# A change to a kernel

A Trainium2 kernel in Tile for eight cores. Each change is traced through the code before it is run; then its result is given, and at the end why.

## The reference

~~~python
import jax, jax.numpy as jnp
from jax import lax
import numpy as np
D_MODEL = 1024
BATCH = 1
SEQ = 2048
DEPTH = 1
CONV_CH = D_MODEL // 2
CONV_K = 31
CONV_GROUPS = 8
POOL_CH = D_MODEL // 2
POOL_WINDOWS = (2, 4, 8, 16)
N_POOL_GROUPS = len(POOL_WINDOWS)
POOL_GROUP_CH = POOL_CH // N_POOL_GROUPS
POOL_GROUP_OUT = D_MODEL // N_POOL_GROUPS
N_BRANCH = 2
COL_A_VAL = CONV_CH
COL_A_GATE = 2 * CONV_CH
COL_POOL = 2 * CONV_CH + POOL_CH
COL_GATE_A = COL_POOL + D_MODEL
IN_COLS = COL_POOL + N_BRANCH * D_MODEL
D_FF = ((8 * D_MODEL // 3 + 127) // 128) * 128
FFN_K = 3
ALPHA = (2.0 * DEPTH) ** 0.25
BETA = (8.0 * DEPTH) ** -0.25
LN_EPS = 1e-5
N_MOD = 6
kernel_name = "hybrid_conformer_pool_deepnorm_adaln_block"
def layer_norm(x, g=None, b=None):
    xf = x.astype(jnp.float32)
    mu = jnp.mean(xf, axis=-1, keepdims=True)
    var = jnp.mean(jnp.square(xf - mu), axis=-1, keepdims=True)
    y = (xf - mu) * lax.rsqrt(var + LN_EPS)
    if g is not None:
        y = y * g.astype(jnp.float32) + b.astype(jnp.float32)
    return y.astype(x.dtype)
def causal_dwconv(x, w, b):
    k, ch = w.shape
    y = lax.conv_general_dilated(
        x, w[:, None, :].astype(x.dtype), window_strides=(1,),
        padding=[(k - 1, 0)], dimension_numbers=("NWC", "WIO", "NWC"),
        feature_group_count=ch)
    return y + b.astype(x.dtype)
def causal_multiscale_pool(u):
    bsz, s, _ = u.shape
    ug = u.reshape(bsz, s, N_POOL_GROUPS, POOL_GROUP_CH).astype(jnp.float32)
    cs = jnp.cumsum(ug, axis=1)
    pos = jnp.arange(s)
    outs = []
    for gi, w in enumerate(POOL_WINDOWS):
        c_g = cs[:, :, gi]
        lag = jnp.pad(c_g, ((0, 0), (w, 0), (0, 0)))[:, :s]
        cnt = jnp.minimum(pos + 1, w).astype(jnp.float32)[None, :, None]
        outs.append((c_g - lag) / cnt)
    pooled = jnp.stack(outs, axis=2)
    return (pooled - ug).astype(u.dtype)
def setup_float32(seed: int = 0) -> dict:
    key = jax.random.key(0)
    ks = jax.random.split(key, 24)
    f32 = jnp.float32
    L = DEPTH
    def nrm(k, shape, scale):
        return jax.random.normal(k, shape, f32) * scale
    def gain(k, shape):
        return 1.0 + 0.05 * jax.random.normal(k, shape, f32)
    return {
        "x": jax.random.normal(ks[0], (BATCH, SEQ, D_MODEL), f32),
        "c": jax.random.normal(ks[1], (BATCH, D_MODEL), f32),
        "w_ada": nrm(ks[2], (L, D_MODEL, N_MOD * D_MODEL), 0.5 * D_MODEL ** -0.5),
        "b_ada": nrm(ks[3], (L, N_MOD * D_MODEL), 0.02),
        "w_in": nrm(ks[4], (L, D_MODEL, IN_COLS), D_MODEL ** -0.5),
        "w_dw_a": nrm(ks[5], (L, CONV_K, CONV_CH), CONV_K ** -0.5),
        "b_dw_a": nrm(ks[6], (L, CONV_CH), 0.02),
        "ln_a_g": gain(ks[7], (L, CONV_CH)),
        "ln_a_b": nrm(ks[8], (L, CONV_CH), 0.02),
        "w_pw_a": nrm(ks[9], (L, CONV_CH, D_MODEL), BETA * CONV_CH ** -0.5),
        "w_pool": nrm(ks[10], (L, N_POOL_GROUPS, POOL_GROUP_CH, POOL_GROUP_OUT), BETA * POOL_GROUP_CH ** -0.5),
        "pool_scale": gain(ks[11], (L, D_MODEL)),
        "w_out": nrm(ks[12], (L, D_MODEL, D_MODEL), BETA * D_MODEL ** -0.5),
        "ln1_g": gain(ks[13], (L, D_MODEL)),
        "ln1_b": nrm(ks[14], (L, D_MODEL), 0.02),
        "w_up": nrm(ks[15], (L, D_MODEL, 2 * D_FF), BETA * D_MODEL ** -0.5),
        "w_dw_f": nrm(ks[16], (L, FFN_K, 2 * D_FF), FFN_K ** -0.5),
        "b_dw_f": nrm(ks[17], (L, 2 * D_FF), 0.02),
        "w_down": nrm(ks[18], (L, D_FF, D_MODEL), BETA * D_FF ** -0.5),
        "ln2_g": gain(ks[19], (L, D_MODEL)),
        "ln2_b": nrm(ks[20], (L, D_MODEL), 0.02),
    }
def reference_float32(x, c, w_ada, b_ada, w_in, w_dw_a, b_dw_a, ln_a_g, ln_a_b, w_pw_a,
              w_pool, pool_scale, w_out, ln1_g, ln1_b, w_up, w_dw_f, b_dw_f,
              w_down, ln2_g, ln2_b):
    bsz, s, _ = x.shape
    for l in range(DEPTH):
        mod = jax.nn.silu(c) @ w_ada[l] + b_ada[l]
        sh1, sc1, g1, sh2, sc2, g2 = jnp.split(mod, N_MOD, axis=-1)
        h = layer_norm(x) * (1.0 + sc1[:, None]) + sh1[:, None]
        proj = h @ w_in[l]
        a_val, a_gate, u_pool, gate_a, gate_b = jnp.split(
            proj, [COL_A_VAL, COL_A_GATE, COL_POOL, COL_GATE_A], axis=-1)
        ya = a_val * jax.nn.sigmoid(a_gate)
        ya = causal_dwconv(ya, w_dw_a[l], b_dw_a[l])
        ya = jax.nn.silu(layer_norm(ya, ln_a_g[l], ln_a_b[l]))
        ya = ya @ w_pw_a[l]
        pooled = causal_multiscale_pool(u_pool)
        yb = jnp.einsum("bsgc,gcd->bsgd", pooled, w_pool[l]).reshape(bsz, s, D_MODEL)
        yb = yb * pool_scale[l]
        merged = jax.nn.sigmoid(gate_a) * ya + jax.nn.sigmoid(gate_b) * yb
        mix = merged @ w_out[l]
        x = layer_norm(ALPHA * x + g1[:, None] * mix, ln1_g[l], ln1_b[l])
        h = layer_norm(x) * (1.0 + sc2[:, None]) + sh2[:, None]
        up = causal_dwconv(h @ w_up[l], w_dw_f[l], b_dw_f[l])
        v, gt = jnp.split(up, 2, axis=-1)
        f = (jax.nn.gelu(gt) * v) @ w_down[l]
        x = layer_norm(ALPHA * x + g2[:, None] * f, ln2_g[l], ln2_b[l])
    return x
_drawn_inputs = setup_float32
def setup_float32(seed=0):
    import zlib
    import numpy as np
    out = dict(_drawn_inputs(seed))
    spreads = {}
    factors = {'b_ada': 8.0,
     'b_dw_a': 8.0,
     'ln_a_g': 33.883,
     'ln_a_b': 64.0,
     'pool_scale': 24.919,
     'ln1_b': 2.865,
     'b_dw_f': 28.287,
     'ln2_b': 2.95}
    for name, (base, spread) in spreads.items():
        noise = np.random.default_rng([zlib.crc32(name.encode()), seed]).standard_normal(out[name].shape)
        drawn = base * np.exp(spread * noise) if base else spread * noise
        out[name] = __import__('jax').numpy.asarray(drawn.astype(out[name].dtype))
    for name, factor in factors.items():
        out[name] = (out[name] * factor).astype(out[name].dtype)
    return out
def setup_inputs():
    return {k: jnp.asarray(v).astype(jnp.bfloat16) for k, v in setup_float32(0).items()}
def reference(**inputs):
    out = reference_float32(**{k: v.astype(jnp.float32) for k, v in inputs.items()})
    return jax.tree.map(lambda v: v.astype(jnp.bfloat16), out)
~~~

## The kernel

This version passes the check below.

~~~python
import numpy as np
import ml_dtypes
from concourse.libnrt import ArmIdentity
from concourse.kernels.custom_comms.operand import get_peer_info
import concourse.bass as bass
import concourse.tile as tile
from concourse import mybir
BF = mybir.dt.bfloat16
F32 = mybir.dt.float32
AF = mybir.ActivationFunctionType
OP = mybir.AluOpType
ALPHA = 2.0 ** 0.25
EPS = 1e-5
NT = 256
HALO = 32
T = NT + HALO
NFF = 22
D = 1024
GROUPS = [list(range(8))]
BY_LOGICAL = {ArmIdentity(k, n=128).logical: ArmIdentity(k, n=128).pa for k in range(128)}
def input_shard_spec():
    return {"x": (None, ("core_a", "core_b", "hbm"), None)}
def consts():
    bf = ml_dtypes.bfloat16
    ident = np.eye(128, dtype=np.float32)
    i4 = np.zeros((128, 32), np.float32)
    for p in range(128):
        i4[p, p % 32] = 1
    esel = np.zeros((128, 32), np.float32)
    for s in range(4):
        for q in range(8):
            j = 30 - 4 * q - s
            if j >= 0:
                esel[j, s * 8 + q] = 0.5
    shared = np.concatenate([ident, i4, esel], axis=1).astype(bf)
    fid = np.zeros((128, 262), np.float32)
    for p in range(128):
        for m in range(128):
            fid[p, m] = p % 64 == m % 64
            fid[p, 128 + m] = p % 32 == m % 32
        fid[p, 256 + p // 64] = 1
        fid[p, 258 + p // 32] = 1
    per = np.zeros((8, 128, 1 + 2 + 64), np.float32)
    for r in range(8):
        per[r, :, 0] = 0.0 if r == 0 else 1.0
        if r > 0:
            for j in range(2):
                per[r, 2 * (r - 1) + j, 1 + j] = 1.0
        for gi, w in enumerate((2, 4, 8, 16)):
            for t in range(16):
                per[r, :, 3 + gi * 16 + t] = w / min(t + 1, w) if r == 0 else 1.0
    return shared, per, fid
def kernel(tc, ins, outs):
    nc = tc.nc
    out = outs[0]
    shared_np, per_np, fid_np = consts()
    shared_d = nc.inline_tensor(shared_np, name="c_shared")
    per_d = nc.inline_tensor(per_np, name="c_per")
    fid_d = nc.inline_tensor(fid_np, name="c_fid")
    x = ins["x"]
    SYNC = mybir.DependencyInfo(mybir.DependencyClass.Sync, mybir.DependencyReason.DATA)
    def after(later, earlier):
        tc.add_manual_dep(later.ins, earlier.ins.name, SYNC, reason="queue depth")
    with tc.sbuf_pool(name="w", bufs=10) as wp, tc.sbuf_pool(name="k", bufs=1) as kp, \
            tc.sbuf_pool(name="d", bufs=2) as dp, tc.sbuf_pool(name="b", bufs=2) as bp, tc.sbuf_pool(name="e", bufs=3) as ep, \
            tc.psum_pool(name="ps", bufs=8) as pp, tc.manual_schedule():
        def bank(shape, dt=F32, name="bank"):
            return pp.tile(shape, dt, tag="bank", name=name)
        c_sb = kp.tile([128, 8], BF, name="c_sb")
        nc.scalar.dma_start(out=c_sb[:], in_=ins["c"][0, :].rearrange("(p j) -> p j", j=8))
        csh = kp.tile([128, 192], BF, name="csh")
        nc.scalar.dma_start(out=csh[:], in_=shared_d[:, :])
        wdw = kp.tile([31, 512], BF, name="wdw")
        nc.scalar.dma_start(out=wdw[:], in_=ins["w_dw_a"][0])
        nc.scalar.preload_act_table_set("gelu_apprx_tanh_and_others")
        xt = kp.tile([128, 2, D], BF, name="xt")
        for i in range(2):
            nc.sync.dma_start(out=xt[:, i, :], in_=x[0, 128 * i:128 * i + 128, :])
        pid = nc.sync.partition_id()
        wa1 = kp.tile([128, 8, 256], BF, name="wa1")
        nc.sync.dma_start(out=wa1[:], in_=ins["w_ada"][0, :, bass.ds(pid * 256, 256)].rearrange("(p j) n -> p j n", j=8))
        ba = kp.tile([128, 6], BF, name="ba")
        nc.sync.dma_start(out=ba[:, 0:2], in_=ins["b_ada"][0, bass.ds(pid * 256, 256)].rearrange("(p b) -> p b", b=2))
        nc.sync.dma_start(out=ba[:, 2:6], in_=ins["b_ada"][0, bass.ds(2048 + pid * 512, 512)].rearrange("(p b) -> p b", b=4))
        ident = csh[:, 0:128]
        i4 = csh[:, 128:160]
        esel = csh[:, 160:192]
        mhalf = kp.tile([128, 4], F32, name="mhalf")
        nc.vector.memset(mhalf[:], -0.5)
        ones_b = kp.tile([128, 1], BF, name="ones_b")
        nc.vector.memset(ones_b[:], 1.0)
        th_c = kp.tile([128, 8], F32, name="th_c")
        nc.scalar.activation(th_c[:], c_sb[:], AF.Tanh, scale=0.5)
        sc_f = kp.tile([128, 8], F32, name="sc_f")
        nc.vector.scalar_tensor_tensor(sc_f[:], th_c[:], 1.0, c_sb[:], OP.add, OP.mult)
        sc = kp.tile([128, 8], BF, name="sc")
        nc.vector.tensor_scalar(sc[:], sc_f[:], 0.5, None, OP.mult)
        def stats(src, n, st, mv):
            for h in range(2):
                nc.vector.bn_stats(st[0:n, h, :], src[h])
            nc.vector.bn_aggr(mv, st[0:n].rearrange("p h f -> p (h f)"))
        st = kp.tile([128, 2, 2, 6], F32, name="st")
        mv = kp.tile([128, 2, 2], F32, name="mv")
        rs = kp.tile([128, 4], F32, name="rs")
        ve = kp.tile([128, 4], F32, name="ve")
        xh = kp.tile([128, 2, D], BF, name="xh", tag="xh")
        def xstats(i):
            n = 128
            stats([xt[0:n, i, 0:512], xt[0:n, i, 512:1024]], n, st[:, i], mv[0:n, i, :])
            nc.vector.tensor_scalar(ve[0:n, i:i + 1], mv[0:n, i, 1:2], EPS, None, OP.add)
        def xpow(i):
            n = 128
            nc.gpsimd.tensor_tensor(rs[0:n, i:i + 1], ve[0:n, i:i + 1], mhalf[0:n, 0:1], OP.pow)
        def xnorm(i):
            n = 128
            nc.vector.tensor_scalar(xh[0:n, i, :], xt[0:n, i, :], mv[0:n, i, 0:1], rs[0:n, i:i + 1], OP.subtract, OP.mult)
        def matvec(wa, nb, boff, name):
            ps = bank([128, nb], name=f"ps_{name}")
            wv_ = wa.rearrange("p j (m b) -> p j b m", b=nb)
            for b in range(nb):
                for j in range(8):
                    nc.tensor.matmul(ps[:, b:b + 1], wv_[:, j, b, :], sc[:, j:j + 1], start=j == 0, stop=j == 7)
            mine = kp.tile([128, nb], F32, name=f"mine_{name}")
            last = nc.vector.tensor_tensor(mine[:], ps[:], ba[:, boff:boff + nb], OP.add)
            return mine, last
        def gather(nb, name, work):
            every = kp.tile([128, 8, nb], F32, name=f"every_{name}")
            with tc.collective(replica_groups=GROUPS, shared_outs=[every[:]], sems=1) as cc:
                mine, last = work()
                inc = cc.remote_dma_broadcast_einops(every[:], mine[:], remote_sem=cc.sems[0], repeat="R p f -> S p R f")
                cc.wait_inc(cc.sems[0], inc, acquire=[every[:]])
            return every[:].rearrange("p r b -> p (r b)"), last
        def warm(n):
            ps = bank([128, 512], name="warm")
            for _ in range(n):
                nc.tensor.matmul(ps[:], ident, xt[:, 0, 0:512], start=True, stop=True)
        def conv_weights():
            psw = bank([128, 16, 8], name="psw")
            for s in range(4):
                for g in range(16):
                    nc.tensor.matmul(psw[32 * s:32 * s + 32, g, :], wdw[:, 32 * g:32 * g + 32], esel[0:31, 8 * s:8 * s + 8],
                                     start=True, stop=True, tile_position=(0, 32 * s), skip_group_check=True)
            wv = kp.tile([128, 16, 8], BF, name="wv")
            nc.scalar.copy(wv[:], psw[:])
            wd_t = bp.tile([128, 4096], BF, tag="big", name="wd")
            wd = wd_t[:].rearrange("p (g q c) -> p g q c", g=16, q=8)
            nc.gpsimd.tensor_tensor(wd.rearrange("p g q c -> p (g q) c"),
                                    i4.unsqueeze(1).broadcast_to([128, 128, 32]),
                                    wv[:].rearrange("p g q -> p (g q)").unsqueeze(2).broadcast_to([128, 128, 32]), OP.mult)
            return wd
        xv = xh[:].rearrange("p i (r c b) -> p i r b c", r=4, b=2)
        pxs = [bank([128, 2, NT], BF, name="ps_xT") for _ in range(4)]
        kord = (0, 2, 1, 3, 4, 6, 5, 7)
        def xT(i):
            for k in kord:
                nc.tensor.transpose(pxs[k // 2][:, k % 2, 128 * i:128 * i + 128], xv[:, i, k // 2, k % 2, :], ident)
        wds = []
        def first_work():
            warm(4)
            xstats(0)
            xpow(0)
            xstats(1)
            xpow(1)
            wds.append(conv_weights())
            xnorm(0)
            r = matvec(wa1[:], 2, 0, "m1")
            xnorm(1)
            xT(0)
            return r
        ev1, mine1_done = gather(2, "m1", first_work)
        wd = wds[0]
        xT(1)
        queue = []
        def stream(out_, in_, gate=None, depth=3):
            d = nc.sync.dma_start(out=out_, in_=in_)
            if gate is not None:
                after(d, gate)
            if len(queue) >= depth:
                after(d, queue[-depth])
            queue.append(d)
        def wpiece(name):
            return wp.tile([128, 4096], BF, tag="w", name=name)
        w_in = ins["w_in"][0].rearrange("(r p b) n -> p r b n", p=128, b=2)
        def kview(t, nk, n):
            return t.rearrange("p (k n) -> p k n", k=nk, n=n)
        wvg = []
        for i in range(2):
            t = wpiece(f"wvg{i}")
            tv = t[:].rearrange("p (h r b n) -> p h r b n", h=2, r=4, b=2)
            for h in range(2):
                for b in range(2):
                    stream(tv[:, h, :, b], w_in[:, :, b, 512 * h + 256 * i:512 * h + 256 * i + 256],
                           gate=mine1_done if len(queue) == 3 else None, depth=5)
            wvg.append(t[:].rearrange("p (h k n) -> p h k n", h=2, k=8))
        cper = kp.tile([128, 67], F32, name="cper")
        nc.sync.dma_start(out=cper[:], in_=per_d[bass.ds(pid, 1), :, :].rearrange("o p f -> (o p) f"))
        mask = cper[:, 0:1]
        wcol = {}
        for i, name in enumerate(("wp", "ga0", "ga1", "gb0", "gb1")):
            if i == 3:
                wa2 = wpiece("wa2")
                for q in range(4):
                    stream(wa2[:].rearrange("p (k n) -> p k n", k=8)[:, 2 * q:2 * q + 2],
                           ins["w_ada"][0, :, bass.ds(2048 + pid * 512, 512)].rearrange("(p j) n -> p j n", j=8)[:, 2 * q:2 * q + 2],
                           depth=4)
            t = wpiece(name)
            c0 = 1024 + 512 * i
            for b in range(2):
                for q in range(2):
                    stream(t[:].rearrange("p (r b n) -> p r b n", r=4, b=2)[:, 2 * q:2 * q + 2, b],
                           w_in[:, 2 * q:2 * q + 2, b, c0:c0 + 512], depth=4)
            wcol[name] = t[:].rearrange("p (k n) -> p k n", k=8)
            if i == 0:
                va = kp.tile([12, 128], BF, name="va")
                for q, n in enumerate(("b_dw_a", "ln_a_g", "ln_a_b")):
                    nc.sync.dma_start(out=va[4 * q:4 * q + 4, :], in_=ins[n][0].rearrange("(k p) -> k p", p=128))
        rows = {}
        def row(n):
            rows[n] = kp.tile([128, D], BF, name=f"row_{n}")
            nc.sync.dma_start(out=rows[n][:], in_=ins[n][0:1, :].partition_broadcast(128))
        wpool = kp.tile([128, 4, 256], BF, name="wpool")
        nc.sync.dma_start(out=wpool[:], in_=ins["w_pool"][0].rearrange("g c d -> c g d"))
        row("pool_scale")
        wo = []
        def load_wo(i):
            t = wpiece(f"wo{i}")
            stream(t[:].rearrange("p (k n) -> p k n", k=4),
                   ins["w_out"][0, 512 * i:512 * i + 512, :].rearrange("(k p) n -> p k n", p=128), depth=2)
            wo.append(t)
        load_wo(0)
        wpw = wpiece("wpw")
        stream(wpw[:].rearrange("p (k n) -> p k n", k=4), ins["w_pw_a"][0].rearrange("(k p) n -> p k n", p=128), depth=2)
        load_wo(1)
        row("ln1_g")
        row("ln1_b")
        vf = kp.tile([44, 4, 128], BF, name="vf")
        for j in range(3):
            nc.sync.dma_start(out=vf[:, j, :], in_=ins["w_dw_f"][0, j].rearrange("(k p) -> k p", p=128))
        nc.sync.dma_start(out=vf[:, 3, :], in_=ins["b_dw_f"][0].rearrange("(k p) -> k p", p=128))
        wup, wdn = [], []
        w_up = ins["w_up"][0].rearrange("(r p b) n -> p r b n", p=128, b=4)
        def load_up(i):
            t = wpiece(f"wup{i}")
            tv = t[:].rearrange("p (h r b n) -> p h r b n", h=2, r=2, b=4)
            for h in range(2):
                for r in range(2):
                    stream(tv[:, h, r], w_up[:, r, :, 2816 * h + 256 * i:2816 * h + 256 * i + 256], depth=7)
            wup.append(t[:].rearrange("p (h k n) -> p h k n", h=2, k=8))
        def load_down(i):
            t = wpiece(f"wdn{i}")
            nk = 4 if i < 5 else 2
            stream(t[:, 0:nk * 1024].rearrange("p (k n) -> p k n", k=nk),
                   ins["w_down"][0, 512 * i:512 * i + 128 * nk, :].rearrange("(k p) n -> p k n", p=128), depth=3)
            wdn.append(t)
        for i in range(4):
            load_up(i)
        fid = kp.tile([128, 262], F32, name="fid")
        nc.sync.dma_start(out=fid[:], in_=fid_d[:, :])
        row2 = {}
        for n in ("ln2_g", "ln2_b"):
            for ways in (2, 4):
                m, d = 128 // ways, D // ways
                t = kp.tile([128, d], BF, name=f"row_{n}{ways}")
                for h in range(ways):
                    nc.sync.dma_start(out=t[m * h:m * h + m, :], in_=ins[n][0:1, d * h:d * h + d].partition_broadcast(m))
                row2[n, ways] = t
        load_down(0)
        for i in range(1, 6):
            load_down(i)
            load_up(i + 3)
        for i in range(9, 11):
            load_up(i)
        hT = kp.tile([128, 8, NT], BF, name="hT", tag="hT")
        sc1p = kp.tile([128, 8], F32, name="sc1p")
        nc.vector.tensor_scalar(sc1p[:], ev1[:, 8:16], 1.0, None, OP.add)
        for k in kord:
            src = pxs[k // 2][:, k % 2, :]
            if k // 2 % 2 == 0:
                nc.vector.tensor_scalar(hT[:, k, :], src, sc1p[:, k:k + 1], ev1[:, k:k + 1], OP.mult, OP.add)
            else:
                nc.scalar.activation(hT[:, k, :], src, AF.Identity, bias=ev1[:, k:k + 1], scale=sc1p[:, k:k + 1])
        def proj(w, t0, n, ps):
            for k in kord:
                nc.tensor.matmul(ps, w[:, k, :], hT[:, k, t0:t0 + n], start=k == 0, stop=k == 7)
        ya = kp.tile([128, 4, T], BF, name="ya")
        ysend = kp.tile([128, 4, HALO], BF, name="ysend")
        yrecv = kp.tile([128, 4, HALO], BF, name="yrecv")
        usend = kp.tile([128, 4, 16], F32, name="usend")
        urecv = kp.tile([128, 4, 16], F32, name="urecv")
        def ring(cc, dst, src, sem):
            for arm in tc.SwitchCoreId([mybir.EngineType.Pool], n=128):
                rank = arm.logical % 8
                peer = get_peer_info(arm.pa, BY_LOGICAL[arm.logical - rank + (rank + 1) % 8])
                engines = [b for b in range(16) if peer.peer_dma_mask >> b & 1][:8]
                cc.remote_dma(dst[:], src[:], remote_sem=sem, pid=peer.peer_pid,
                              routing_id=peer.peer_routing_id, dma_engine_mask=sum(1 << b for b in engines))
            cc.wait_inc(sem, 8, acquire=[dst[:]])
        u_t = kp.tile([128, 4, T], F32, name="u", tag="t_u")
        sA_t = kp.tile([128, 4, T], F32, name="sA", tag="t_sA")
        sB_t = kp.tile([128, 4, T], F32, name="sB", tag="t_sB")
        u, sA, sB = u_t[:], sA_t[:], sB_t[:]
        selb = kp.tile([16, 2], BF, name="selb")
        R = kp.tile([128, 4, 4, T], BF, name="R", tag="f")
        every2 = kp.tile([128, 8, 4], F32, name="every_m2")
        def halos_and_m2(cc):
            for c in range(4):
                w = wvg[c // 2]
                c0 = (c % 2) * 128
                pg = bank([128, NT], name="pg")
                proj(w[:, 1, :, c0:c0 + 128], 0, NT, pg[:])
                pv = bank([128, NT], name="pv")
                proj(w[:, 0, :, c0:c0 + 128], 0, NT, pv[:])
                tg = dp.tile([128, NT], BF, name="tg")
                nc.scalar.activation(tg[:], pg[:], AF.Tanh, scale=0.5)
                nc.vector.scalar_tensor_tensor(ya[:, c, HALO:T], tg[:], 1.0, pv[:], OP.add, OP.mult)
            nc.vector.tensor_copy(ysend[:], ya[:, :, NT:T])
            ring(cc, yrecv, ysend, cc.sems[0])
            for c in range(4):
                pu = bank([128, NT], name="pu")
                proj(wcol["wp"][:, :, 128 * c:128 * c + 128], 0, NT, pu[:])
                nc.scalar.copy(u[:, c, HALO:T], pu[:])
            nc.scalar.copy(usend[:], u[:, :, T - 16:T])
            ring(cc, urecv, usend, cc.sems[1])
            nc.vector.tensor_copy(selb[:], cper[0:16, 1:3])
            for sh in range(4):
                for g in range(4):
                    nc.vector.tensor_copy(R[32 * sh:32 * sh + 32, :, g, HALO + sh:T], ya[32 * g:32 * g + 32, :, HALO:T - sh])
            nc.vector.tensor_scalar(ya[:, :, 0:HALO], yrecv[:], mask, None, OP.mult)
            for sh in range(4):
                for g in range(4):
                    nc.vector.tensor_copy(R[32 * sh:32 * sh + 32, :, g, sh:HALO + sh], ya[32 * g:32 * g + 32, :, 0:HALO])
            gates(0, 1)
            mine, _ = matvec(wa2[:].rearrange("p (k n) -> p k n", k=8), 4, 2, "m2")
            inc = cc.remote_dma_broadcast_einops(every2[:], mine[:], remote_sem=cc.sems[2], repeat="R p f -> S p R f")
            cc.wait_inc(cc.sems[2], inc, acquire=[every2[:]])
            nc.gpsimd.tensor_tensor(u[:, :, 16:HALO], urecv[:], mask.unsqueeze(2).broadcast_to([128, 4, 16]), OP.mult)
            cur = u
            for lev in range(4):
                sh = 1 << lev
                lo = 15 + (2 << lev)
                nxt = sA if lev % 2 == 0 else sB
                nc.gpsimd.tensor_tensor(nxt[:, lev:4, lo:T], cur[:, lev:4, lo:T], cur[:, lev:4, lo - sh:T - sh], OP.add)
                cur = nxt
        tab_t = bp.tile([128, 4096], BF, tag="big", name="tab")
        tab = tab_t[:].rearrange("p (a m t) -> p a m t", a=2, m=8)
        def gate_half(ab, i, half, mid=None):
            w = wcol[("ga0", "ga1", "gb0", "gb1")[2 * ab + half]]
            ps = bank([128, 4, 128], name="pgate")
            for mm in range(4):
                proj(w[:, :, 128 * mm:128 * mm + 128], 128 * i, 128, ps[:, mm, :])
                if mm == 1 and mid is not None:
                    mid()
            nc.scalar.activation(tab[:, ab, 4 * half:4 * half + 4, 128 * i:128 * i + 128], ps[:], AF.Tanh, scale=0.5)
        def gates(ab, i):
            gate_half(ab, i, 0)
            gate_half(ab, i, 1)
        with tc.collective(replica_groups=GROUPS, shared_outs=[yrecv[:], urecv[:], every2[:]], sems=3) as cc:
            halos_and_m2(cc)
        ev2 = every2[:].rearrange("p r b -> p (r b)")
        psv = bank([128, 12], BF, name="psv")
        nc.tensor.transpose(psv[:], va[:], ident[0:12, 0:12])
        vaT = kp.tile([128, 12], F32, name="vaT")
        nc.scalar.copy(vaT[:], psv[:])
        y = kp.tile([128, 2, 4, NT], BF, name="y", tag="y")
        for k in range(4):
            ps = bank([128, NT], name="pconv")
            for q in range(8):
                for g in range(4):
                    nc.tensor.matmul(ps[32 * g:32 * g + 32, :], wd[:, 4 * k + g, q, :],
                                     R[:, k, g, HALO - 4 * q:HALO - 4 * q + NT], start=q == 0, stop=q == 7,
                                     tile_position=(0, 32 * g), skip_group_check=True)
            nc.scalar.activation(y[:, 0, k, :], ps[:], AF.Identity, bias=vaT[:, k:k + 1])
            nc.scalar.activation(y[:, 1, k, :], ps[:], AF.Square, bias=vaT[:, k:k + 1])
        gb = kp.tile([128, 16], BF, name="gb")
        nc.vector.tensor_scalar(gb[:, 0:8], ev2[:, 0:8], 0.25 / ALPHA, None, OP.mult)
        nc.vector.tensor_scalar(gb[:, 8:16], ev2[:, 24:32], 1.0 / ALPHA, None, OP.mult)
        sc2p = kp.tile([128, 8], F32, name="sc2p")
        nc.vector.tensor_scalar(sc2p[:], ev2[:, 16:24], 1.0, None, OP.add)
        sh2 = ev2[:, 8:16]
        sh2m = kp.tile([128, 8], F32, name="sh2m")
        nc.vector.tensor_scalar(sh2m[:], sh2, mask, None, OP.mult)
        pl = kp.tile([128, 4, NT], BF, name="pl")
        def pooled(g):
            sw = sA if g % 2 == 0 else sB
            nc.vector.tensor_tensor(sw[:, g, HALO:HALO + 16], sw[:, g, HALO:HALO + 16], cper[:, 3 + 16 * g:19 + 16 * g], OP.mult)
            nc.vector.scalar_tensor_tensor(pl[:, g, :], sw[:, g, HALO:T], 1.0 / (2 << g), u[:, g, HALO:T], OP.mult, OP.subtract)
        wpl = kp.tile([128, 4, 256], BF, name="wpl")
        def pool_weights():
            nc.vector.scalar_tensor_tensor(wpl[:].rearrange("p g d -> p (g d)"), wpool[:].rearrange("p g d -> p (g d)"), 2.0,
                                           rows["pool_scale"][:], OP.mult, OP.mult)
        pooled(0)
        pooled(1)
        gate_half(1, 1, 0)
        pst = bank([128, 2, 2], name="pst")
        for i in range(2):
            for j in range(2):
                for k in range(4):
                    nc.tensor.matmul(pst[:, i, j:j + 1], y[:, j, k, 128 * i:128 * i + 128], ones_b[:], start=k == 0, stop=k == 3)
        sst = kp.tile([128, 2, 2], F32, name="sst")
        nc.vector.tensor_scalar(sst[:], pst[:], 1.0 / 512, None, OP.mult)
        m2t = kp.tile([128, 2], F32, name="m2t")
        nc.vector.tensor_tensor(m2t[:], sst[:, :, 0], sst[:, :, 0], OP.mult)
        vt = kp.tile([128, 2], F32, name="vt")
        nc.vector.tensor_tensor(vt[:], sst[:, :, 1], m2t[:], OP.subtract)
        nc.vector.tensor_scalar(vt[:], vt[:], 0.0, EPS, OP.max, OP.add)
        pooled(2)
        rr = kp.tile([128, 2], F32, name="rr")
        nc.gpsimd.tensor_tensor(rr[:], vt[:], mhalf[:, 0:2], OP.pow)
        rb = kp.tile([128, 2, 2], BF, name="rb")
        nc.vector.scalar_tensor_tensor(rb[:, 1, :], sst[:, :, 0], -1.0, rr[:], OP.mult, OP.mult)
        nc.vector.tensor_copy(rb[:, 0, :], rr[:])
        grow = kp.tile([128, 2, D], BF, name="grow")
        for gi in range(2):
            for r in range(2):
                ps = bank([128, 128, 4], name="ps_g")
                for b in range(4):
                    k = 8 * gi + 4 * r + b
                    nc.tensor.matmul(ps[:, :, b], gb[:, k:k + 1].broadcast_to([128, 128]), ident, start=True, stop=True)
                nc.scalar.copy(grow[:, gi, 512 * r:512 * r + 512], ps[:].rearrange("p n b -> p (n b)"))
        def prescale(eng, t, k0, k1, gi):
            v = t[:, 1024 * k0:1024 * k1].rearrange("p (k n) -> p k n", n=1024)
            eng.tensor_tensor(v, v, grow[:, gi:gi + 1, :].broadcast_to([128, k1 - k0, D]), OP.mult)
        prs = bank([128, 2, 2, 128], name="prs")
        RS = kp.tile([128, 2, 2, 128], BF, name="RS")
        def stat_rows():
            for i in (1, 0):
                for j in range(2):
                    nc.tensor.matmul(prs[:, i, j, :], rb[:, j, i:i + 1].broadcast_to([128, 128]), ident, start=True, stop=True)
        gate_half(1, 1, 1, stat_rows)
        nc.vector.tensor_copy(RS[:, 1], prs[:, 1])
        ya2 = kp.tile([128, 4, NT], BF, name="ya2")
        def ynorm(i, fill=None):
            ts = slice(128 * i, 128 * i + 128)
            t1 = kp.tile([128, 4, 128], BF, name="t1", tag="t1")
            nc.vector.tensor_tensor(t1[:], y[:, 0, :, ts], RS[:, i, 0:1, :].broadcast_to([128, 4, 128]), OP.mult)
            nc.vector.tensor_tensor(t1[:], t1[:], RS[:, i, 1:2, :].broadcast_to([128, 4, 128]), OP.add)
            t2 = kp.tile([128, 4, 128], BF, name="t2", tag="t2")
            z = kp.tile([128, 4, 128], BF, name="z", tag="z")
            for k in range(4):
                nc.vector.tensor_scalar(z[:, k, :], t1[:, k, :], vaT[:, 4 + k:5 + k], vaT[:, 8 + k:9 + k], OP.mult, OP.add)
            nc.scalar.activation(t2[:], z[:], AF.Tanh, scale=0.5)
            if fill is not None:
                fill()
            nc.vector.scalar_tensor_tensor(ya2[:, :, ts], t2[:], 1.0, z[:], OP.add, OP.mult)
        gate_half(0, 0, 0)
        prescale(nc.gpsimd, wo[0], 0, 2, 0)
        prescale(nc.gpsimd, wo[1], 0, 2, 0)
        def ynorm_fill():
            pool_weights()
            pooled(3)
        ynorm(1, ynorm_fill)
        gate_half(0, 0, 1)
        nc.vector.tensor_copy(RS[:, 0], prs[:, 0])
        ynorm(0, lambda: prescale(nc.vector, wo[0], 2, 4, 0))
        mg = kp.tile([128, 8, NT], BF, name="mg")
        wpwv = wpw[:].rearrange("p (k n) -> p k n", k=4)
        def merge_mm(i, part=(0, 4)):
            ts = slice(128 * i, 128 * i + 128)
            res = {}
            for m in part:
                pb = bank([128, 4, 128], name="pb")
                pa = bank([128, 4, 128], name="pa")
                for mm in range(4):
                    mi = m + mm
                    nc.tensor.matmul(pb[:, mm, :], wpl[:, mi // 2, (mi % 2) * 128:(mi % 2) * 128 + 128], pl[:, mi // 2, ts], start=True, stop=True)
                for mm in range(4):
                    for k in range(4):
                        nc.tensor.matmul(pa[:, mm, :], wpwv[:, k, 128 * (m + mm):128 * (m + mm) + 128], ya2[:, k, ts], start=k == 0, stop=k == 3)
                res[m] = (pa, pb)
            return res
        def merge_dve(i, m, banks, fill=None):
            ts = slice(128 * i, 128 * i + 128)
            pa, pb = banks[m]
            mb = dp.tile([128, 4, 128], BF, name="mb")
            nc.vector.scalar_tensor_tensor(mb[:], tab[:, 1, m:m + 4, ts], 1.0, pb[:], OP.add, OP.mult)
            if fill is not None:
                fill()
            ma = kp.tile([128, 4, 128], BF, name="ma", tag="ma")
            nc.vector.scalar_tensor_tensor(ma[:], tab[:, 0, m:m + 4, ts], 1.0, pa[:], OP.add, OP.mult)
            nc.vector.tensor_tensor(mg[:, m:m + 4, ts], ma[:], mb[:], OP.add)
        x1 = kp.tile([128, 2, D], BF, name="x1")
        xh2 = kp.tile([128, 2, D], BF, name="xh2", tag="xh")
        h2 = kp.tile([128, 8, NT + 2], BF, name="h2")
        x2v = xh2[:].rearrange("p i (r c b) -> p i r b c", r=2, b=4)
        pm = [[None, None], [None, None]]
        def outproj(i, k0, k1):
            for h in range(2):
                if k0 == 0:
                    pm[i][h] = bank([128, 512], name="pm")
                    nc.tensor.matmul(pm[i][h][:], ident, xt[:, i, 512 * h:512 * h + 512], start=True, stop=False)
            for h in range(2):
                for k in range(k0, k1):
                    nc.tensor.matmul(pm[i][h][:], mg[:, k, 128 * i:128 * i + 128],
                                     wo[k // 4][:, (k % 4) * 1024 + 512 * h:(k % 4) * 1024 + 512 * h + 512],
                                     start=False, stop=k == 7)
        mstat = [kp.tile([128, 2, 2, 6], F32, name=f"ms{i}") for i in range(2)]
        magg = [kp.tile([128, 2, 4], F32, name=f"ma_{i}") for i in range(2)]
        def ln_pow(i, n, eps):
            s_, a_ = mstat[i], magg[i]
            nc.vector.bn_aggr(a_[:, n, 0:2], s_[:, n].rearrange("p h f -> p (h f)"))
            nc.vector.tensor_scalar(a_[:, n, 2:3], a_[:, n, 1:2], eps, None, OP.add)
            nc.gpsimd.tensor_tensor(a_[:, n, 3:4], a_[:, n, 2:3], mhalf[:, 0:1], OP.pow)
        def mid_stats(i, fill=None):
            for h in range(2):
                nc.vector.bn_stats(mstat[i][:, 0, h, :], pm[i][h][:])
                if h == 0 and fill is not None:
                    fill()
            ln_pow(i, 0, EPS / ALPHA ** 2)
        def mid_affine(i, fill=None):
            a_ = magg[i]
            lt = [dp.tile([128, 512], F32, name="lt", tag="lt") for h in range(2)]
            for h in range(2):
                sl = slice(512 * h, 512 * h + 512)
                nc.vector.scalar_tensor_tensor(lt[h][:], pm[i][h][:], a_[:, 0, 0:1], rows["ln1_g"][:, sl], OP.subtract, OP.mult)
            for h in range(2):
                sl = slice(512 * h, 512 * h + 512)
                nc.vector.scalar_tensor_tensor(x1[:, i, sl], lt[h][:], a_[:, 0, 3:4], rows["ln1_b"][:, sl], OP.mult, OP.add)
                if h == 0 and fill is not None:
                    fill()
            for h in range(2):
                nc.vector.bn_stats(mstat[i][:, 1, h, :], x1[:, i, 512 * h:512 * h + 512])
            ln_pow(i, 1, EPS)
        def mid_norm(i):
            a_ = magg[i]
            nb = dp.tile([128, 1], F32, name="nb")
            nc.vector.scalar_tensor_tensor(nb[:], a_[:, 1, 0:1], -1.0, a_[:, 1, 3:4], OP.mult, OP.mult)
            for h in range(2):
                sl = slice(512 * h, 512 * h + 512)
                if h == 0 or i == 0:
                    nc.vector.tensor_scalar(xh2[:, i, sl], x1[:, i, sl], a_[:, 1, 0:1], a_[:, 1, 3:4], OP.subtract, OP.mult)
                else:
                    nc.scalar.activation(xh2[:, i, sl], x1[:, i, sl], AF.Identity, bias=nb[:], scale=a_[:, 1, 3:4])
        def h2T_mm(i):
            ps = [bank([128, 4, 128], BF, name="ps_h2") for _ in range(2)]
            for k in range(8):
                nc.tensor.transpose(ps[k % 2][:, k // 2, :], x2v[:, i, k // 4, k % 4, :], ident)
            return ps
        def h2T_evac(i, ps):
            dst = slice(2 + 128 * i, 130 + 128 * i)
            for k in range(8):
                src = ps[k % 2][:, k // 2, :]
                if k % 2 == 0:
                    nc.vector.tensor_scalar(h2[:, k, dst], src, sc2p[:, k:k + 1], sh2[:, k:k + 1], OP.mult, OP.add)
                else:
                    nc.scalar.activation(h2[:, k, dst], src, AF.Identity, bias=sh2[:, k:k + 1], scale=sc2p[:, k:k + 1])
        mm1 = merge_mm(1)
        gate_half(1, 0, 0)
        merge_dve(1, 0, mm1)
        merge_dve(1, 4, mm1)
        prescale(nc.vector, wo[1], 2, 4, 0)
        mm0 = merge_mm(0, (0,))
        merge_dve(0, 0, mm0)
        outproj(1, 0, 8)
        gate_half(1, 0, 1)
        mm0.update(merge_mm(0, (4,)))
        outproj(0, 0, 4)
        mid_stats(1)
        mid_affine(1)
        merge_dve(0, 4, mm0, lambda: mid_norm(1))
        hal = kp.tile([16, D], BF, name="hal")
        with tc.collective(replica_groups=GROUPS, shared_outs=[hal[:]], sems=1) as cc:
            inc = cc.remote_dma_broadcast_einops(hal[:], xh2[126:128, 1, :], remote_sem=cc.sems[0], repeat="R p f -> S (R p) f")
            cc.wait_inc(cc.sems[0], inc, acquire=[hal[:]])
        hp1 = h2T_mm(1)
        outproj(0, 4, 8)
        h2T_evac(1, hp1)
        mid_stats(0)
        mid_affine(0)
        f = kp.tile([128, NFF, NT], BF, name="f", tag="f")
        def up_mm(ps, j, h, c0, c1):
            w = wup[j // 2]
            for k in range(8):
                nc.tensor.matmul(ps, w[:, h, k, (j % 2) * 128:(j % 2) * 128 + 128], h2[:, k, c0:c1],
                                 start=k == 0, stop=k == 7)
        psf = bank([128, 4, 44], BF, name="psf")
        for j in range(4):
            nc.tensor.transpose(psf[:, j, :], vf[:, j, :], ident[0:44, 0:44])
        vfT = kp.tile([128, 4, 44], F32, name="vfT")
        nc.scalar.copy(vfT[:], psf[:])
        early = [(j, h) for j in range(8) for h in (1, 0)]
        pre = [kp.tile([128, 8, T], BF, name=f"pre{i}", tag=f"t_{n}") for i, n in enumerate(("u", "sA"))]
        upre = {jh: pre[n // 8][:, n % 8, 0:NT + 2] for n, jh in enumerate(early)}
        def early_up(jh):
            ps = bank([128, 128], name="pup1")
            up_mm(ps[:], *jh, 130, 258)
            nc.scalar.copy(upre[jh][:, 130:258], ps[:])
        for jh in early[:8]:
            early_up(jh)
        mid_norm(0)
        for jh in early[8:14]:
            early_up(jh)
        ph = bank([128, 8, 2], name="ph")
        halv = hal[:].rearrange("q (r c b) -> q r b c", r=2, b=4)
        for k in range(8):
            nc.tensor.matmul(ph[:, k, :], halv[:, k // 4, k % 4, :], selb[:], start=True, stop=True)
        hp0 = h2T_mm(0)
        for jh in early[14:]:
            early_up(jh)
        hh = kp.tile([128, 8, 2], F32, name="hh")
        nc.vector.tensor_tensor(hh[:], ph[:], sc2p[:].unsqueeze(2).broadcast_to([128, 8, 2]), OP.mult)
        nc.vector.tensor_tensor(h2[:, :, 0:2], hh[:], sh2m[:].unsqueeze(2).broadcast_to([128, 8, 2]), OP.add)
        h2T_evac(0, hp0)
        for i in range(6):
            for k in range(0, 4 if i < 5 else 2, 2):
                prescale(nc.gpsimd, wdn[i], k, k + 2, 1)
        def rest_mm(jh):
            ps = bank([128, 130], name="pup0")
            up_mm(ps[:], *jh, 0, 130)
            return ps
        def up_full(j, h):
            if (j, h) in upre:
                return upre[j, h]
            ps = bank([128, NT + 2], name="pup")
            up_mm(ps[:], j, h, 0, 258)
            return ps[:]
        def tap(out_, u_, k, m):
            nc.vector.scalar_tensor_tensor(out_[:], u_[:, k:k + NT], vfT[:, k, m:m + 1], out_[:], OP.mult, OP.add)
        for jh in early[:4]:
            ps = rest_mm(jh)
            if jh[1]:
                nc.scalar.copy(upre[jh][:, 0:130], ps[:])
            else:
                nc.vector.tensor_copy(upre[jh][:, 0:130], ps[:])
        pend = None
        for j in range(NFF):
            mg_, mv_ = NFF + j, j
            rests = [(jh, rest_mm(jh)) for jh in ((j + 2, 1), (j + 2, 0)) if jh in upre]
            ug = up_full(j, 1)
            uv = up_full(j, 0)
            g = ep.tile([128, NT], BF, name="fg")
            nc.scalar.activation(g[:], ug[:, 2:NT + 2], AF.Identity, bias=vfT[:, 3, mg_:mg_ + 1], scale=vfT[:, 2, mg_:mg_ + 1])
            v = ep.tile([128, NT], BF, name="fv")
            nc.scalar.activation(v[:], uv[:, 2:NT + 2], AF.Identity, bias=vfT[:, 3, mv_:mv_ + 1], scale=vfT[:, 2, mv_:mv_ + 1])
            split = (j, 0) not in upre and j % 3 != 0
            if split:
                v1 = ep.tile([128, NT], BF, name="fv1")
                nc.scalar.mul(v1[:], uv[:, 1:NT + 1], vfT[:, 1, mv_:mv_ + 1])
            for jh, ps in rests:
                nc.scalar.copy(upre[jh][:, 0:130], ps[:])
            if pend is not None:
                pj, pg_, pv_ = pend
                gl = dp.tile([128, NT], BF, name="gl")
                nc.scalar.activation(gl[:], pg_[:], AF.Gelu_apprx_tanh)
            tap(g, ug, 1, mg_)
            tap(v, uv, 0, mv_)
            tap(g, ug, 0, mg_)
            if split:
                nc.vector.tensor_tensor(v[:], v[:], v1[:], OP.add)
            else:
                tap(v, uv, 1, mv_)
            if pend is not None:
                nc.vector.tensor_tensor(f[:, pj, :], gl[:], pv_[:], OP.mult)
            pend = (j, g, v)
        pj, pg_, pv_ = pend
        gl = dp.tile([128, NT], BF, name="gl")
        nc.scalar.activation(gl[:], pg_[:], AF.Gelu_apprx_tanh)
        nc.vector.tensor_tensor(f[:, pj, :], gl[:], pv_[:], OP.mult)
        pieces = [(0, 64, 2), (64, 64, 2), (128, 64, 2), (192, 32, 4), (224, 32, 4)]
        outv = out[0].rearrange("(r t) d -> t r d", r=8)
        def down(q, mid=None):
            t0, n, ways = pieces[q]
            i, m0, d = t0 // 128, t0 % 128, D // ways
            ps = bank([128, d], name="pd")
            for h in range(ways):
                nc.tensor.matmul(ps[n * h:n * h + n, :], ident[:, m0:m0 + n], x1[:, i, d * h:d * h + d],
                                 start=True, stop=False, tile_position=(0, n * h), skip_group_check=True)
            for j in range(NFF):
                for h in range(ways):
                    o = (j % 4) * 1024 + d * h
                    nc.tensor.matmul(ps[n * h:n * h + n, :], f[:, j, t0:t0 + n], wdn[j // 4][:, o:o + d],
                                     start=False, stop=j == NFF - 1, tile_position=(0, n * h), skip_group_check=True)
                if j == 10 // (4 // ways) and mid is not None:
                    mid()
            return ps
        recs = []
        for q in range(3):
            rec_t = wpiece(f"rec{q}")
            recs.append(rec_t[:].rearrange("p (r d) -> p r d", r=8))
        rec_t = wpiece("rec3")
        for q in range(2):
            recs.append(rec_t[:, 2048 * q:2048 * q + 2048].rearrange("p (r d) -> p r d", r=8))
        def endstats(q, ps):
            ways = pieces[q][2]
            s_ = dp.tile([128, 6], F32, name="es")
            nc.vector.bn_stats(s_[:], ps[:])
            sw = dp.tile([128, 4, 6], F32, name="esw")
            nc.vector.tensor_tensor(sw[:, 0:ways, :], s_[:].unsqueeze(1).broadcast_to([128, ways, 6]),
                                    fid[:, 254 + ways:254 + 2 * ways].unsqueeze(2).broadcast_to([128, ways, 6]), OP.mult)
            return sw
        def endln(q, ps, sw, cc):
            t0, n, ways = pieces[q]
            d = D // ways
            pg = bank([128, 24], name="pgm")
            nc.tensor.matmul(pg[:, 0:6 * ways], fid[:, 64 * ways - 128:64 * ways], sw[:, 0:ways, :].rearrange("p w s -> p (w s)"),
                             start=True, stop=True)
            a_ = dp.tile([128, 4], F32, name="ea")
            nc.vector.bn_aggr(a_[:, 0:2], pg[:, 0:6 * ways])
            nc.vector.tensor_scalar(a_[:, 2:3], a_[:, 1:2], EPS / ALPHA ** 2, None, OP.add)
            nc.gpsimd.tensor_tensor(a_[:, 3:4], a_[:, 2:3], mhalf[:, 0:1], OP.pow)
            t = dp.tile([128, 512], F32, name="lt", tag="lt")
            nc.vector.scalar_tensor_tensor(t[:, 0:d], ps[:], a_[:, 0:1], row2["ln2_g", ways][:], OP.subtract, OP.mult)
            o = recs[q][:, 0, :]
            nc.vector.scalar_tensor_tensor(o, t[:, 0:d], a_[:, 3:4], row2["ln2_b", ways][:], OP.mult, OP.add)
            for arm in tc.SwitchCoreId([mybir.EngineType.Pool, mybir.EngineType.SP, mybir.EngineType.Activation], n=128):
                rank = arm.logical % 8
                if rank:
                    peer = get_peer_info(arm.pa, BY_LOGICAL[arm.logical - rank])
                    cc.remote_dma(recs[q][:, rank, :], o, remote_sem=cc.sems[q], pid=peer.peer_pid,
                                  routing_id=peer.peer_routing_id, dma_engine_mask=peer.peer_dma_mask)
                else:
                    if q == 0:
                        cc.wait_entry_barrier(synchronizes=recs)
                    inc = 0
                    for r in range(1, 8):
                        inc += bin(get_peer_info(BY_LOGICAL[arm.logical + r], arm.pa).peer_dma_mask).count("1")
                    cc.wait_inc(cc.sems[q], inc, acquire=[recs[q]])
                    for h in range(ways):
                        (nc.scalar, nc.sync)[h % 2].dma_start(out=outv[t0:t0 + n, :, d * h:d * h + d],
                                                              in_=recs[q][n * h:n * h + n, :, :])
        with tc.collective(replica_groups=GROUPS, shared_outs=recs, sems=5) as cc:
            ps = down(0)
            for q in range(5):
                sw = endstats(q, ps)
                if q < 4:
                    ps_n = down(q + 1, mid=lambda: endln(q, ps, sw, cc))
                    ps = ps_n
                else:
                    endln(q, ps, sw, cc)
~~~

## The check

Each version is built for the chip and then run in the instruction-level simulator with its race detector on. The run must end, and the outputs must be finite and agree with the reference within bounds. A version can fail by a data race, a semaphore race, a deadlock, NaN or inf, wrong values, a read of memory that it has not written, or a refusal by the build. The simulator fills memory that was never written with NaN and refuses most reads of bytes that still belong to an earlier tile. Tile gives a tile its slot at its first write; tiles of one tag take their slots in the order in which the code first writes them, while other ready work may be reordered; a deadlock over slots is found when the kernel is built.

## Change 1, to the kernel above

~~~diff
--- before.py
+++ after.py
@@ -487,12 +487,12 @@
             for h in range(2):
                 if k0 == 0:
                     pm[i][h] = bank([128, 512], name="pm")
-                    nc.tensor.matmul(pm[i][h][:], ident, xt[:, i, 512 * h:512 * h + 512], start=True, stop=False)
+                    nc.scalar.copy(pm[i][h][:], xt[:, i, 512 * h:512 * h + 512])
             for h in range(2):
                 for k in range(k0, k1):
                     nc.tensor.matmul(pm[i][h][:], mg[:, k, 128 * i:128 * i + 128],
                                      wo[k // 4][:, (k % 4) * 1024 + 512 * h:(k % 4) * 1024 + 512 * h + 512],
-                                     start=False, stop=k == 7)
+                                     start=False, stop=k == 7, skip_group_check=True)
         mstat = [kp.tile([128, 2, 2, 6], F32, name=f"ms{i}") for i in range(2)]
         magg = [kp.tile([128, 2, 4], F32, name=f"ma_{i}") for i in range(2)]
         def ln_pow(i, n, eps):
@@ -580,33 +580,45 @@
         early = [(j, h) for j in range(8) for h in (1, 0)]
         pre = [kp.tile([128, 8, T], BF, name=f"pre{i}", tag=f"t_{n}") for i, n in enumerate(("u", "sA"))]
         upre = {jh: pre[n // 8][:, n % 8, 0:NT + 2] for n, jh in enumerate(early)}
-        def early_up(jh):
+        def rest_mm(jh):
+            ps = bank([128, 130], name="pup0")
+            up_mm(ps[:], *jh, 0, 130)
+            return ps
+        def early_mm(jh):
             ps = bank([128, 128], name="pup1")
             up_mm(ps[:], *jh, 130, 258)
+            return jh, ps
+        def early_copy(jh, ps):
             nc.scalar.copy(upre[jh][:, 130:258], ps[:])
+        def rest_copy(jh, ps):
+            nc.scalar.copy(upre[jh][:, 0:130], ps[:])
         for jh in early[:8]:
-            early_up(jh)
+            early_copy(*early_mm(jh))
         mid_norm(0)
-        for jh in early[8:14]:
-            early_up(jh)
+        for jh in early[8:11]:
+            early_copy(*early_mm(jh))
         ph = bank([128, 8, 2], name="ph")
         halv = hal[:].rearrange("q (r c b) -> q r b c", r=2, b=4)
         for k in range(8):
             nc.tensor.matmul(ph[:, k, :], halv[:, k // 4, k % 4, :], selb[:], start=True, stop=True)
         hp0 = h2T_mm(0)
-        for jh in early[14:]:
-            early_up(jh)
+        late = [early_mm(jh) for jh in early[11:14]]
         hh = kp.tile([128, 8, 2], F32, name="hh")
         nc.vector.tensor_tensor(hh[:], ph[:], sc2p[:].unsqueeze(2).broadcast_to([128, 8, 2]), OP.mult)
         nc.vector.tensor_tensor(h2[:, :, 0:2], hh[:], sh2m[:].unsqueeze(2).broadcast_to([128, 8, 2]), OP.add)
         h2T_evac(0, hp0)
+        for e in late:
+            early_copy(*e)
+        for jh in early[:4]:
+            ps = rest_mm(jh)
+            if jh[1]:
+                rest_copy(jh, ps)
+            else:
+                nc.vector.tensor_copy(upre[jh][:, 0:130], ps[:])
+        late = [early_mm(jh) for jh in early[14:]]
         for i in range(6):
             for k in range(0, 4 if i < 5 else 2, 2):
                 prescale(nc.gpsimd, wdn[i], k, k + 2, 1)
-        def rest_mm(jh):
-            ps = bank([128, 130], name="pup0")
-            up_mm(ps[:], *jh, 0, 130)
-            return ps
         def up_full(j, h):
             if (j, h) in upre:
                 return upre[j, h]
@@ -615,12 +627,6 @@
             return ps[:]
         def tap(out_, u_, k, m):
             nc.vector.scalar_tensor_tensor(out_[:], u_[:, k:k + NT], vfT[:, k, m:m + 1], out_[:], OP.mult, OP.add)
-        for jh in early[:4]:
-            ps = rest_mm(jh)
-            if jh[1]:
-                nc.scalar.copy(upre[jh][:, 0:130], ps[:])
-            else:
-                nc.vector.tensor_copy(upre[jh][:, 0:130], ps[:])
         pend = None
         for j in range(NFF):
             mg_, mv_ = NFF + j, j
@@ -635,8 +641,10 @@
             if split:
                 v1 = ep.tile([128, NT], BF, name="fv1")
                 nc.scalar.mul(v1[:], uv[:, 1:NT + 1], vfT[:, 1, mv_:mv_ + 1])
-            for jh, ps in rests:
-                nc.scalar.copy(upre[jh][:, 0:130], ps[:])
+            for e in rests:
+                rest_copy(*e)
+            if j in (0, 1):
+                early_copy(*late[j])
             if pend is not None:
                 pj, pg_, pv_ = pend
                 gl = dp.tile([128, NT], BF, name="gl")
@@ -662,8 +670,7 @@
             i, m0, d = t0 // 128, t0 % 128, D // ways
             ps = bank([128, d], name="pd")
             for h in range(ways):
-                nc.tensor.matmul(ps[n * h:n * h + n, :], ident[:, m0:m0 + n], x1[:, i, d * h:d * h + d],
-                                 start=True, stop=False, tile_position=(0, n * h), skip_group_check=True)
+                nc.scalar.copy(ps[n * h:n * h + n, :], x1[m0:m0 + n, i, d * h:d * h + d])
             for j in range(NFF):
                 for h in range(ways):
                     o = (j % 4) * 1024 + d * h
~~~

### Trace

1. The diff, in order.
 - `outproj`: the seeding matmul `ident` × `xt` with `start=True` becomes `nc.scalar.copy(pm[i][h][:], xt[...])`, fp32 into a [128, 512] tile of tag "bank". The accumulating matmuls gain `skip_group_check=True` and keep `start=False`.
 - Early up-projection: `early_up` is split into `early_mm` and `early_copy`. `rest_mm` moves up and `rest_copy` is new. Entries 11 to 13 and 14 to 15 of `early` are held as `late`.
 - The `rest_mm` loop over `early[:4]` moves to just after `h2T_evac(0, hp0)`.
 - Main loop: `rest_copy(*e)`, and `early_copy(*late[j])` for j = 0 and 1.
 - `down`: the `ident` × `x1` matmuls with `start=True` become `nc.scalar.copy(ps[n * h:n * h + n, :], x1[m0:m0 + n, ...])`.

2. Operands of the new copies. `xt` and `x1` are bf16 in SBUF; `pm` and `pd` are F32. The Trainium skill's PSUM page lets ScalarE write PSUM with a 4-byte dtype, so the dtype is legal. In `down`, q = 0 copies partitions 0..63 to 0..63 (h=0) and to 64..127 (h=1); q = 4 has t0 = 224, m0 = 96, n = 32 and copies 96..127 to 0, 32, 64 and 96. All starts are multiples of 32. Sizes are 512 fp32 for two ways and 256 for four, so each fits one bank. `x1` is fully written by `mid_affine` before. This closes.

3. Split of the early matmuls: does any entry lose its copy? Entries 0..7, then 8..10, copy at once. Entries 11, 12, 13 copy after `h2T_evac(0, hp0)`. `late` is then rebound to entries 14 and 15, that is (7,1) and (7,0), copied at j = 0 and j = 1. The first reader of columns 130:258 of (7,·) is `up_full(7, ...)` at j = 7. Columns 0:130 for j = 7 come from `rests` at j = 5. All 16 are written before they are read, and `early_mm` returns `(jh, ps)`, which matches `early_copy(jh, ps)`; `rest_mm` returns only `ps`.

4. `rests` needs pairs for `rest_copy(*e)`: the unchanged line is `rests = [(jh, rest_mm(jh)) for jh in ...]`, so each e is `(jh, ps)`. The signatures agree. `up_mm`, `upre` and `vfT` exist before use.

5. Do the held banks exhaust the eight slots? Before `h2T_evac(0, hp0)` the held ones are `ph`, two of `ps_h2`, and three of `late`: six. The `hh` multiply reads `ph`, and the evacuation frees the two. Three copies then free `late`. Four `rest_mm` tiles each have their copy directly after. Two `late` banks then persist to j = 0 and 1. At j = 0 the `rests` add two, and `up_full(0, ·)` takes none as (0,·) is in `upre`: four in all. At j = 1 the count is three. No cycle of slots arises, so no deadlock here.

6. `rest_mm(early[:4])` reads `h2[:, k, 0:130]`. Columns 0:2 come from the add with `sh2m`, columns 2:130 from `h2T_evac(0, hp0)`; both precede it in the text. This closes.

7. Now the seed in `outproj`. The question is whether `start=False` matmuls add onto a ScalarE write. Per the Trainium skill's PSUM page, ScalarE writes neither set nor clear the `has_written` bits, and a matmul without `first_mm` adds where the bit is set and overwrites where it is clear. With the removed matmul gone, no matmul of this group has `start=True`. The outcome therefore depends on the bits left by the bank's earlier tenant.

8. Which tenants can leave all 512 columns set in all four quadrants? A `start=True` matmul clears the whole 2 KiB bank in the quadrants it writes, then sets only its own columns; a bf16 transpose clears the bits too and sets none. Tenants preceding `pm` run by hand:
 - `pgate`: four `proj` calls, each with `start=k == 0`. The fourth clears the bits of columns 0..383 and leaves 384..511 set.
 - `pa` and `pb`: the last mm has `start=True` on 128 columns, leaving only 384..511.
 - `prs`: the last start covers 128 columns (i=0, j=1), so 128..255 stay set.
 - `ps_g`: `ps[:, :, b]` with b = 3 last leaves every fourth column.
 - `pconv`: 256 columns in each quadrant.
 - `pst`: the last start has one column.
 Only `warm` writes all 512 in one `start=True` matmul, at the start of the kernel; well over eight tiles follow it before `pm`, many of them held together (`psw`, `ps_m1`, then four `pxs`, the `pg`/`pv` pairs, `pu`, gates), and every later tenant clears.

9. Could `warm`'s bank escape reuse and serve `pm`? At most one of the four `pm` tiles could use that bank; each of the other three has a tenant from the list in step 8 or an earlier one with partial columns. No choice of slots preserves all seeds.

10. First effect by numbers: suppose `pm[1][0]` follows a `pgate`. At k = 0 the matmul finds bits clear on columns 0..383, overwrites the copied `xt`, and sets the bits. Columns 384..511 add onto `xt`. Matmuls k = 1..7 add everywhere. Three quarters of the half row then hold `g1·mix/ALPHA` without x. `mid_stats` and `mid_affine` normalise that to `x1`. The values remain finite: every overwritten element is a real product.

11. The same question for `down`. `pd` for q = 0 spans 512 columns. Its recent tenants in the loop are `pup` with 258 columns and `pup0` with 130. Columns 258..511 at least have clear bits, so `f` × `wdn` at j = 0 overwrites the `x1` seed there. Residual lost again, finite.

12. Could ordering or the build stop it earlier? The copy and the first matmul write the same tile, so Tile orders them; no bank conflict follows. `skip_group_check=True` is on the new open groups in `outproj`, and already on those in `down`. Nothing printed shows another refusal.

13. Weighing: the early/rest reshuffle closes in steps 3 to 6. The lost seeds of steps 8 to 11 are met on every schedule, first in `pm`, and remove the residual x from much of the row, far beyond rounding. The forecast is finite but wrong output.

Verdict before the run: it gives wrong values (chance of passing: 4 in 100).

### Result

The version gave wrong values.

~~~text
AssertionError: relative error 7.701796e-01 > 2e-2
assert 0.7701795832657219 < 0.02
~~~

## Trying a fix

Steps 7 to 11 found this. The relative error 7.701796e-01 against 2e-2 is a finite wrong value, as expected when `start=False` matmuls overwrite the ScalarE seeds of `pm` and `pd`. Each seed must come from TensorE with `start=True`, under the normal group check in `outproj`.

~~~diff
--- before.py
+++ after.py
@@ -488,10 +488,10 @@
                 if k0 == 0:
                     pm[i][h] = bank([128, 512], name="pm")
-                    nc.scalar.copy(pm[i][h][:], xt[:, i, 512 * h:512 * h + 512])
+                    nc.tensor.matmul(pm[i][h][:], ident, xt[:, i, 512 * h:512 * h + 512], start=True, stop=False)
             for h in range(2):
                 for k in range(k0, k1):
                     nc.tensor.matmul(pm[i][h][:], mg[:, k, 128 * i:128 * i + 128],
                                      wo[k // 4][:, (k % 4) * 1024 + 512 * h:(k % 4) * 1024 + 512 * h + 512],
-                                     start=False, stop=k == 7, skip_group_check=True)
+                                     start=False, stop=k == 7)
         mstat = [kp.tile([128, 2, 2, 6], F32, name=f"ms{i}") for i in range(2)]
         magg = [kp.tile([128, 2, 4], F32, name=f"ma_{i}") for i in range(2)]
@@ -671,5 +671,6 @@
             ps = bank([128, d], name="pd")
             for h in range(ways):
-                nc.scalar.copy(ps[n * h:n * h + n, :], x1[m0:m0 + n, i, d * h:d * h + d])
+                nc.tensor.matmul(ps[n * h:n * h + n, :], ident[:, m0:m0 + n], x1[:, i, d * h:d * h + d],
+                                 start=True, stop=False, tile_position=(0, n * h), skip_group_check=True)
             for j in range(NFF):
                 for h in range(ways):
~~~

Each `pm` half and each `pd` quadrant range again opens with one TensorE write that sets every column it later accumulates, so x and `x1` stay in the sums. The reordered early and rest copies remain. At most six banks of eight are held around `h2T_evac(0, hp0)` and four at j = 0, and all sixteen entries are copied before use. A hidden slot or ordering fault in that reshuffle is the remaining risk, and it looks small. Chance of passing: 94 in 100.

The patched version passed the check.

The run confirms that the full patch passes with the reordered early and rest matmuls in place; the patched version was not run on a chip. The patch cures the fault and gives up both ScalarE seeds, the part of the change that took work off TensorE. The `outproj` and `down` hunks were not tested apart, so neither is proven alone. The sentence before the patch that each seed must come from TensorE is too strict: x or `x1` could also be added after the sum has left PSUM.

## Why change 1 failed

The deciding rule is on the Trainium skill's PSUM page: ScalarE writes neither set nor clear the `has_written` bits, and a matmul without `first_mm` overwrites where the bit is clear. Before the change, the `ident` matmuls with `start=True` protected both sums, since they wrote the seed and set the bits of its columns. In `down` the ways write different quadrants, so their clears do not meet.

By the page's measurements a chip would also lose the seed without an error (not run).

The trace in hindsight. The forecast was right. Step 7 decided it by setting the ScalarE seed against the bit rule, and step 8 supplied the column counts. The 384..511 of `pgate`, the 128..255 of `prs`, the 258 and 130 columns of step 11 and the bank counts of step 5 all recount. Step 10 rests on a supposed tenant, "suppose `pm[1][0]` follows a `pgate`", since the slot order is not printed; `pa` and `pb` leave the same columns. Step 11 works out only the first `pd`. The patched version keeps the reshuffle of the early and rest matmuls and passes, which agrees with steps 3 to 6. How much of the error each seed causes stays open.

To carry over. When a nonzero PSUM seed moves from a `start=True` matmul to a ScalarE or VectorE write on trn2, ask which `has_written` bits the bank's earlier tenants left: the first `start=False` matmul to reach an element overwrites the seed if its bit is clear, and adds to it if the bit is set.
